# Final combine of the expert stage: the weighted sum of the two gathered expert rows shared between the tensor, scalar and vector engines

A Trainium2 kernel in raw Bass, reviewed for correctness before it was run.

## The reference

~~~python
import math
import jax
import jax.numpy as jnp
from jax import lax
import numpy as np
D_MODEL = 1024
BATCH = 1
SEQ = 1024
DEPTH = 2
GRID_W = 64
CTX_LEN = 256
HEAD_DIM = 64
ROPE_THETA = 10000.0
ROPE_PAIRS_PER_AXIS = HEAD_DIM // 4
QBLOCK = 128
WINDOW = 128
A_HEADS = 8
A_KV_HEADS = 2
B_HEADS = 4
B_V_DIM = 2 * HEAD_DIM
C_HEADS = 8
C_KV_HEADS = 2
N_BRANCHES = 3
A_WIDTH = A_HEADS * HEAD_DIM
B_WIDTH = B_HEADS * B_V_DIM
C_WIDTH = C_HEADS * HEAD_DIM
Q_SIZES = (A_HEADS * HEAD_DIM, B_HEADS * 2 * HEAD_DIM, C_HEADS * HEAD_DIM, N_BRANCHES * D_MODEL)
KV_SIZES = (A_KV_HEADS * HEAD_DIM, A_KV_HEADS * HEAD_DIM, B_HEADS * 2 * HEAD_DIM, B_HEADS * B_V_DIM,
            C_KV_HEADS * HEAD_DIM, C_KV_HEADS * HEAD_DIM)
Q_COLS = sum(Q_SIZES)
IN_COLS = Q_COLS + sum(KV_SIZES)
N_GROUPS = 4
EXPERTS_PER_GROUP = 8
N_EXPERTS = N_GROUPS * EXPERTS_PER_GROUP
TOP_K = 2
EXPERT_HIDDEN = D_MODEL // 2
N_MOD = 6
EPS = 1e-6
NEG_INF = -1e30
kernel_name = "hybrid_diffusion_backbone_ctx_prefix"
def rms_norm(x, gain=None):
    xf = x.astype(jnp.float32)
    y = xf * lax.rsqrt(jnp.mean(xf * xf, axis=-1, keepdims=True) + EPS)
    if gain is not None:
        y = y * gain.astype(jnp.float32)
    return y.astype(x.dtype)
def modulate(x, shift, scale):
    return x * (1 + scale) + shift
def split_cols(t, sizes):
    return jnp.split(t, np.cumsum(sizes)[:-1].tolist(), axis=-1)
def axial_rope_tables(n_tokens):
    rows = n_tokens // GRID_W
    row = jnp.repeat(jnp.arange(rows, dtype=jnp.float32), GRID_W)
    col = jnp.tile(jnp.arange(GRID_W, dtype=jnp.float32), rows)
    freqs = ROPE_THETA ** (-jnp.arange(ROPE_PAIRS_PER_AXIS, dtype=jnp.float32) / ROPE_PAIRS_PER_AXIS)
    ang = jnp.concatenate([row[:, None] * freqs, col[:, None] * freqs], axis=-1)
    return jnp.cos(ang), jnp.sin(ang)
def apply_rope(x, rope):
    cos, sin = rope
    shape = (cos.shape[0],) + (1,) * (x.ndim - 3) + (cos.shape[1],)
    cos, sin = cos.reshape(shape), sin.reshape(shape)
    half = HEAD_DIM // 2
    xf = x.astype(jnp.float32)
    x1, x2 = xf[..., :half], xf[..., half:]
    return jnp.concatenate([x1 * cos - x2 * sin, x1 * sin + x2 * cos], axis=-1).astype(x.dtype)
def split_queries(qg, P, rope):
    aq, bq, cq, gates = split_cols(qg, Q_SIZES)
    n, t = qg.shape[:2]
    aq = rms_norm(aq.reshape(n, t, A_HEADS, HEAD_DIM), P["a_qnorm"])
    bq = rms_norm(bq.reshape(n, t, B_HEADS, 2, HEAD_DIM), P["b_qnorm"])
    cq = rms_norm(cq.reshape(n, t, C_HEADS, HEAD_DIM), P["c_qnorm"])
    if rope is not None:
        aq, bq, cq = apply_rope(aq, rope), apply_rope(bq, rope), apply_rope(cq, rope)
    aq = aq.reshape(n, t, A_KV_HEADS, A_HEADS // A_KV_HEADS, HEAD_DIM)
    cq = cq.reshape(n, t, C_KV_HEADS, C_HEADS // C_KV_HEADS, HEAD_DIM)
    return aq, bq, cq, gates
def split_keys_values(kv, P, rope):
    ak, av, bk, bv, ck, cv = split_cols(kv, KV_SIZES)
    n, s = kv.shape[:2]
    ak = rms_norm(ak.reshape(n, s, A_KV_HEADS, HEAD_DIM), P["a_knorm"])
    bk = rms_norm(bk.reshape(n, s, B_HEADS, 2, HEAD_DIM), P["b_knorm"])
    ck = rms_norm(ck.reshape(n, s, C_KV_HEADS, HEAD_DIM), P["c_knorm"])
    if rope is not None:
        ak, bk, ck = apply_rope(ak, rope), apply_rope(bk, rope), apply_rope(ck, rope)
    av = av.reshape(n, s, A_KV_HEADS, HEAD_DIM)
    bv = bv.reshape(n, s, B_HEADS, B_V_DIM)
    cv = cv.reshape(n, s, C_KV_HEADS, HEAD_DIM)
    return ak, av, bk, bv, ck, cv
def gqa_attend(q, k, v, mask=None, sink=None):
    s = jnp.einsum("btkgd,bskd->bkgts", q, k).astype(jnp.float32) * (q.shape[-1] ** -0.5)
    if mask is not None:
        s = jnp.where(mask, s, NEG_INF)
    if sink is not None:
        snk = jnp.broadcast_to(sink.astype(jnp.float32).reshape(1, k.shape[2], -1, 1, 1), s.shape[:-1] + (1,))
        p = jax.nn.softmax(jnp.concatenate([s, snk], axis=-1), axis=-1)[..., :-1]
    else:
        p = jax.nn.softmax(s, axis=-1)
    o = jnp.einsum("bkgts,bskd->btkgd", p.astype(v.dtype), v)
    return o.reshape(o.shape[:2] + (-1,))
def diff_attend(q, k, v, lam, subln_gain, lam_init):
    s = jnp.einsum("btncd,bsncd->bncts", q, k).astype(jnp.float32) * (q.shape[-1] ** -0.5)
    p = jax.nn.softmax(s, axis=-1)
    a = p[:, :, 0] - lam * p[:, :, 1]
    o = jnp.einsum("bnts,bsne->btne", a.astype(v.dtype), v)
    o = rms_norm(o, subln_gain) * (1.0 - lam_init)
    return o.reshape(o.shape[:2] + (-1,))
def sweep_query_blocks(attend_block, q):
    n, length = q.shape[:2]
    nb = length // QBLOCK
    qb = jnp.moveaxis(q.reshape((n, nb, QBLOCK) + q.shape[2:]), 1, 0)
    o = lax.map(lambda a: attend_block(a[0], a[1]), (jnp.arange(nb), qb))
    return jnp.moveaxis(o, 0, 1).reshape(n, length, -1)
def windowed_latent(q, k_lat, v_lat, k_ctx, v_ctx, sink):
    length = k_lat.shape[1]
    span = QBLOCK + 2 * WINDOW
    pad = ((0, 0), (WINDOW, WINDOW), (0, 0), (0, 0))
    kp, vp = jnp.pad(k_lat, pad), jnp.pad(v_lat, pad)
    rel = jnp.arange(span)[None, :] - WINDOW - jnp.arange(QBLOCK)[:, None]
    band = jnp.abs(rel) <= WINDOW
    ctx_cols = jnp.ones((QBLOCK, k_ctx.shape[1]), dtype=bool)
    def block(b, qb):
        start = b * QBLOCK
        kb = lax.dynamic_slice_in_dim(kp, start, span, axis=1)
        vb = lax.dynamic_slice_in_dim(vp, start, span, axis=1)
        kpos = start - WINDOW + jnp.arange(span)
        valid = band & ((kpos >= 0) & (kpos < length))[None, :]
        mask = jnp.concatenate([valid, ctx_cols], axis=-1)
        return gqa_attend(qb, jnp.concatenate([kb, k_ctx], axis=1), jnp.concatenate([vb, v_ctx], axis=1), mask, sink)
    return sweep_query_blocks(block, q)
def merge_branches(ya, yb, yc, gates, P):
    g = jax.nn.sigmoid(gates.astype(jnp.float32)).astype(ya.dtype)
    ga, gb, gc = jnp.split(g, N_BRANCHES, axis=-1)
    m = ga * (ya @ P["w_branch_a"]) + gb * (yb @ P["w_branch_b"]) + gc * (yc @ P["w_branch_c"])
    return m @ P["w_out"]
def hier_moe(h, w_rg, w_re, w_gate, w_up, w_down):
    n = h.shape[0]
    g_logits = (h @ w_rg).astype(jnp.float32)
    g_prob = jax.nn.softmax(g_logits, axis=-1)
    g_idx = jnp.argmax(g_logits, axis=-1)
    g_w = jnp.take_along_axis(g_prob, g_idx[:, None], axis=-1)
    e_logits = (h @ w_re).astype(jnp.float32).reshape(n, N_GROUPS, EXPERTS_PER_GROUP)
    e_in_group = jnp.take_along_axis(e_logits, g_idx[:, None, None], axis=1)[:, 0]
    top_v, top_i = lax.top_k(e_in_group, TOP_K)
    w = jax.nn.softmax(top_v, axis=-1) * g_w
    flat_e = (g_idx[:, None] * EXPERTS_PER_GROUP + top_i).reshape(-1)
    order = jnp.argsort(flat_e)
    tok = order // TOP_K
    sizes = jnp.bincount(flat_e, length=N_EXPERTS).astype(jnp.int32)
    xs = h[tok]
    a = lax.ragged_dot(xs, w_gate, sizes)
    u = lax.ragged_dot(xs, w_up, sizes)
    y = lax.ragged_dot(jax.nn.silu(a) * u, w_down, sizes)
    y = y * w.reshape(-1)[order][:, None].astype(y.dtype)
    return jax.ops.segment_sum(y, tok, num_segments=n)
def hybrid_layer(l, x, ctx, silu_c, silu_c_ctx, P, rope, need_ctx):
    n, length, d = x.shape
    c_len = ctx.shape[1]
    mod = (silu_c @ P["w_ada"] + P["b_ada"]).reshape(n, N_MOD, 1, d)
    cmod = (silu_c_ctx @ P["w_ada"] + P["b_ada"]).reshape(N_MOD, 1, 1, d)
    lam_init = 0.8 - 0.6 * math.exp(-0.3 * l)
    lam = (jnp.exp(jnp.sum(P["lambda_q1"].astype(jnp.float32) * P["lambda_k1"].astype(jnp.float32)))
           - jnp.exp(jnp.sum(P["lambda_q2"].astype(jnp.float32) * P["lambda_k2"].astype(jnp.float32)))
           + lam_init)
    h = modulate(rms_norm(x), mod[:, 0], mod[:, 1])
    hc = modulate(rms_norm(ctx), cmod[0], cmod[1])
    proj = h @ P["w_in"]
    aq, bq, cq, gates = split_queries(proj[..., :Q_COLS], P, rope)
    ak, av, bk, bv, ck, cv = split_keys_values(proj[..., Q_COLS:], P, rope)
    if need_ctx:
        cproj = hc @ P["w_in"]
        ckv_in = cproj[..., Q_COLS:]
    else:
        ckv_in = hc @ P["w_in"][:, Q_COLS:]
    xak, xav, xbk, xbv, xck, xcv = split_keys_values(ckv_in, P, None)
    k_a, v_a = jnp.concatenate([ak, xak], axis=1), jnp.concatenate([av, xav], axis=1)
    k_b, v_b = jnp.concatenate([bk, xbk], axis=1), jnp.concatenate([bv, xbv], axis=1)
    ya = sweep_query_blocks(lambda b, qb: gqa_attend(qb, k_a, v_a), aq)
    yb = sweep_query_blocks(lambda b, qb: diff_attend(qb, k_b, v_b, lam, P["b_subln"], lam_init), bq)
    yc = windowed_latent(cq, ck, cv, xck, xcv, P["c_sink"])
    x = x + mod[:, 2] * merge_branches(ya, yb, yc, gates, P)
    if need_ctx:
        caq, cbq, ccq, cgates = split_queries(cproj[..., :Q_COLS], P, None)
        cya = gqa_attend(caq, xak, xav)
        cyb = diff_attend(cbq, xbk, xbv, lam, P["b_subln"], lam_init)
        cyc = gqa_attend(ccq, xck, xcv, sink=P["c_sink"])
        ctx = ctx + cmod[2] * merge_branches(cya, cyb, cyc, cgates, P)
    h2 = modulate(rms_norm(x), mod[:, 3], mod[:, 4])
    tokens = h2.reshape(n * length, d)
    if need_ctx:
        hc2 = modulate(rms_norm(ctx), cmod[3], cmod[4])
        tokens = jnp.concatenate([tokens, hc2.reshape(n * c_len, d)], axis=0)
    f = hier_moe(tokens, P["w_router_group"], P["w_router_expert"], P["w_exp_gate"], P["w_exp_up"], P["w_exp_down"])
    f = f.astype(x.dtype)
    x = x + mod[:, 5] * f[: n * length].reshape(n, length, d)
    if need_ctx:
        ctx = ctx + cmod[5] * f[n * length:].reshape(n, c_len, d)
    return x, ctx
def setup_inputs(seed: int = 0) -> dict:
    key = jax.random.key(seed)
    ks = jax.random.split(key, 28)
    f32 = jnp.float32
    nrm = lambda k, shape, s: jax.random.normal(k, shape, f32) * s
    gain = lambda k, shape: 1.0 + 0.05 * jax.random.normal(k, shape, f32)
    D = D_MODEL
    return {
        "x": nrm(ks[0], (BATCH, SEQ, D), 1.0),
        "c": nrm(ks[1], (BATCH, D), 1.0),
        "ctx": nrm(ks[2], (BATCH, CTX_LEN, D), 1.0),
        "c_ctx": nrm(ks[3], (D,), 1.0),
        "w_ada": nrm(ks[4], (DEPTH, D, N_MOD * D), 0.5 * D ** -0.5),
        "b_ada": nrm(ks[5], (DEPTH, N_MOD * D), 0.02),
        "w_in": nrm(ks[6], (DEPTH, D, IN_COLS), D ** -0.5),
        "a_qnorm": gain(ks[7], (DEPTH, HEAD_DIM)),
        "a_knorm": gain(ks[8], (DEPTH, HEAD_DIM)),
        "b_qnorm": gain(ks[9], (DEPTH, HEAD_DIM)),
        "b_knorm": gain(ks[10], (DEPTH, HEAD_DIM)),
        "c_qnorm": gain(ks[11], (DEPTH, HEAD_DIM)),
        "c_knorm": gain(ks[12], (DEPTH, HEAD_DIM)),
        "lambda_q1": nrm(ks[13], (DEPTH, HEAD_DIM), 0.1),
        "lambda_k1": nrm(ks[14], (DEPTH, HEAD_DIM), 0.1),
        "lambda_q2": nrm(ks[15], (DEPTH, HEAD_DIM), 0.1),
        "lambda_k2": nrm(ks[16], (DEPTH, HEAD_DIM), 0.1),
        "b_subln": gain(ks[17], (DEPTH, B_V_DIM)),
        "c_sink": nrm(ks[18], (DEPTH, C_HEADS), 0.5),
        "w_branch_a": nrm(ks[19], (DEPTH, A_WIDTH, D), A_WIDTH ** -0.5),
        "w_branch_b": nrm(ks[20], (DEPTH, B_WIDTH, D), B_WIDTH ** -0.5),
        "w_branch_c": nrm(ks[21], (DEPTH, C_WIDTH, D), C_WIDTH ** -0.5),
        "w_out": nrm(ks[22], (DEPTH, D, D), D ** -0.5),
        "w_router_group": nrm(ks[23], (DEPTH, D, N_GROUPS), D ** -0.5),
        "w_router_expert": nrm(ks[24], (DEPTH, D, N_EXPERTS), D ** -0.5),
        "w_exp_gate": nrm(ks[25], (DEPTH, N_EXPERTS, D, EXPERT_HIDDEN), D ** -0.5),
        "w_exp_up": nrm(ks[26], (DEPTH, N_EXPERTS, D, EXPERT_HIDDEN), D ** -0.5),
        "w_exp_down": nrm(ks[27], (DEPTH, N_EXPERTS, EXPERT_HIDDEN, D), EXPERT_HIDDEN ** -0.5),
    }
def reference(x, c, ctx, c_ctx, w_ada, b_ada, w_in, a_qnorm, a_knorm, b_qnorm, b_knorm, c_qnorm, c_knorm,
              lambda_q1, lambda_k1, lambda_q2, lambda_k2, b_subln, c_sink, w_branch_a, w_branch_b, w_branch_c,
              w_out, w_router_group, w_router_expert, w_exp_gate, w_exp_up, w_exp_down):
    rope = axial_rope_tables(x.shape[1])
    silu_c = jax.nn.silu(c)
    silu_c_ctx = jax.nn.silu(c_ctx)
    for l in range(DEPTH):
        P = {
            "w_ada": w_ada[l], "b_ada": b_ada[l], "w_in": w_in[l],
            "a_qnorm": a_qnorm[l], "a_knorm": a_knorm[l], "b_qnorm": b_qnorm[l], "b_knorm": b_knorm[l],
            "c_qnorm": c_qnorm[l], "c_knorm": c_knorm[l],
            "lambda_q1": lambda_q1[l], "lambda_k1": lambda_k1[l], "lambda_q2": lambda_q2[l], "lambda_k2": lambda_k2[l],
            "b_subln": b_subln[l], "c_sink": c_sink[l],
            "w_branch_a": w_branch_a[l], "w_branch_b": w_branch_b[l], "w_branch_c": w_branch_c[l], "w_out": w_out[l],
            "w_router_group": w_router_group[l], "w_router_expert": w_router_expert[l],
            "w_exp_gate": w_exp_gate[l], "w_exp_up": w_exp_up[l], "w_exp_down": w_exp_down[l],
        }
        x, ctx = hybrid_layer(l, x, ctx, silu_c, silu_c_ctx, P, rope, l < DEPTH - 1)
    return x
_drawn_inputs = setup_inputs
def setup_inputs(seed=0):
    import zlib
    import numpy as np
    out = dict(_drawn_inputs(seed))
    spreads = {}
    factors = {'a_qnorm': 8.0,
     'a_knorm': 8.0,
     'b_qnorm': 8.0,
     'b_knorm': 8.0,
     'c_qnorm': 8.0,
     'c_knorm': 8.0,
     'lambda_q1': 8.0,
     'lambda_k1': 8.0,
     'lambda_q2': 8.0,
     'lambda_k2': 8.0,
     'b_subln': 4.646,
     'c_sink': 8.0}
    for name, (base, spread) in spreads.items():
        noise = np.random.default_rng([zlib.crc32(name.encode()), seed]).standard_normal(out[name].shape)
        drawn = base * np.exp(spread * noise) if base else spread * noise
        out[name] = jnp.asarray(drawn.astype(out[name].dtype))
    for name, factor in factors.items():
        out[name] = (out[name] * factor).astype(out[name].dtype)
    return out
~~~

## The kernel before

This version passed the check below.

Parts that the change does not touch are left out, as marked.

~~~python
from collections import namedtuple
from contextlib import ExitStack
import math
import numpy as np
import concourse.bass as bass
from concourse import mybir
P = 128
F32 = mybir.dt.float32
F32R = mybir.dt.float32r
BF16 = mybir.dt.bfloat16
I32 = mybir.dt.int32
U32 = mybir.dt.uint32
ALU = mybir.AluOpType
ACT = mybir.ActivationFunctionType
AX = mybir.AxisListType
ds = bass.ds
DEPTH, D, SEQ, CTX = 2, 1024, 1024, 256
T = SEQ + CTX
NT, NL = T // P, SEQ // P
KD = D // P
HD = 64
N_MOD = 6
EPS = 1e-6
NEG = -1e30
GRID_W, THETA = 64, 10000.0
A_Q, B_Q, C_Q, GATES = 0, 512, 1024, 1536
A_K, A_V, B_K, B_V, C_K, C_V = 4608, 4736, 4864, 5376, 5888, 6016
QK_PAIRS = 18
PAIR_AQ, PAIR_BQ, PAIR_CQ, PAIR_BK, PAIR_AK, PAIR_CK = 0, 4, 8, 12, 16, 17
V_COLS = 768
NG, EG, NE, EH = 4, 8, 32, 512
MAX_JOBS = (2 * T // P + NE) // 2 * 2
Y_COLS = 3 * 512
# ... lines 34 to 46 left out
class Stage:
# ... lines 48 to 53 left out
    def sb(self, name, shape, dt=F32, ctx=None):
        return (ctx or self.ctx).enter_context(self.nc.sbuf_tensor(f"{self.name}_{name}", shape, dt))
    def ps(self, name, shape, ctx=None):
        return (ctx or self.ctx).enter_context(self.nc.psum_tensor(f"{self.name}_{name}", shape, F32))
    def sem(self, name):
        s = self.ctx.enter_context(self.nc.semaphore(f"{self.name}_{name}"))
# ... lines 60 to 65 left out
    def pool_dma(self, name):
        return Event(Stage.whole_kernel.enter_context(self.nc.semaphore(f"{self.name}_{name}")), 0, 16)
# ... lines 68 to 81 left out
def stage_modulation(nc, io, scr):
    COLS, STRIPS = 2 * D, 4
    with Stage(nc, "modulation") as st:
# ... lines 85 to 96 left out
        with nc.Block() as block:
# ... lines 98 to 130 left out
            def _(dve):
                dve.wait_ge(b_in.sem, b_in.done(STRIPS - 1))
                dve.wait_ge(done.sem, done.done(0))
                for j in range(STRIPS):
                    q = slice(32 * j, 32 * j + 2)
                    dve.tensor_tensor(row[q, :], acc[q, :], bias[q, :], ALU.add).then_inc(add.sem, 1)
def mod_rows(scr, l, j, dst, eng):
    return eng.dma_start(dst, scr["mod"][l, :, j * D:(j + 1) * D].partition_broadcast(P))
# ... lines 139 to 150 left out
def project_heads(nc, io, scr, l, nq, st, inner, ident, hT, ahead):
    def sb(name, shape, dt=F32):
        return st.sb(name, shape, dt, inner)
    COLS, PIECES, SLOTS, RAWS, TABLES = 512, 4, 6, 3, 3
    KP = KD // PIECES
    SWEEPS, VALUES = 6, 5
# ... lines 157 to 168 left out
    RING = 3
# ... lines 170 to 195 left out
    KINDS = ("a_knorm", "c_knorm", "b_knorm", "a_qnorm", "b_qnorm", "c_qnorm")
# ... lines 197 to 219 left out
    with nc.Block() as block:
# ... lines 221 to 310 left out
        def _(act):
# ... lines 312 to 347 left out
            for p in range(SWEEPS):
                for s in range(n_steps[p]):
# ... lines 350 to 362 left out
                    if g < n_heads:
                        w = heads_of(p) * HD
                        if g >= 1:
                            act.wait_ge(ss.sem, ss.done(g - 1))
                        act.activation(square[:, 0:w], acc[g % 2][:, 0:w], ACT.Square).then_inc(sq.sem, 1)
                    v = value_number(g)
                    if v is not None:
                        c0, w = (256, 256) if p == 0 else (0, 512)
                        if v >= 2:
                            act.wait_ge(v_out[v % 2].sem, v_out[v % 2].done(v // 2 - 1))
                        act.copy(v_staged(v)[:, 0:w], acc[g % 2][:, c0:c0 + w]).then_inc(v_ev.sem, 1)
                    if g < n_heads:
                        n = heads_of(p)
# ... lines 376 to 463 left out
        def _(pool):
            TABLE_PARTS = ((0, 0, 0, HD), (1, 0, HD // 2, HD // 2), (1, HD // 2, 0, HD // 2))
# ... lines 466 to 493 left out
            TABLE_AT = {(0, 4): 2, (1, 1): 3, (1, 4): 4, (2, 2): 5}
# ... lines 495 to 510 left out
        def _(pe):
            PASSES = ((0, 0), (0, 1), (1, 0))
# ... lines 513 to 557 left out
SCORE_SCALE = HD ** -0.5
MERGE_ROWS = (KD + 4) * P
# ... lines 560 to 579 left out
def attend_gqa(nc, io, scr, l, nq, st, shared, banded, first=None, before_it=None, ahead=None):
    q_pair, k_pair, v_col, y_col = (PAIR_CQ, PAIR_CK, P, 2 * 512) if banded else (PAIR_AQ, PAIR_AK, 0, 0)
    NS = 2 * nq
# ... lines 583 to 685 left out
    def sync_last(sp):
        for b in range(2):
            sp.wait_ge(y_out[b].sem, y_out[b].done(3))
    def tensor(pe):
        def transposes(i, s):
            g, b, sx = i * NS + s, s % 2, steps[s]
# ... lines 692 to 778 left out
    def vector(dve):
# ... lines 780 to 788 left out
        def copy_halves(i, s):
            g, b = i * NS + s, s % 2
            dve.wait_ge(pv.sem, pv.done(g))
            if later(g, 2):
                dve.wait_ge(tb.sem, tb.done(g - 2))
            dve.tensor_copy(halves_out[b][:, :], acc[b][:, 0:P]).then_inc(hc.sem, 1)
        def finish(i, s):
            g, b, hb, k = i * NS + s, s % 2, s // nq, s % 4
# ... lines 797 to 852 left out
def attend_b(nc, io, scr, l, nq, st, shared, before_it, ahead):
    NH, VD = 4, 2 * HD
# ... lines 855 to 939 left out
    def sync_last(sp):
        sp.wait_ge(y_out.sem, y_out.done(NH - 1))
    def tensor(pe):
        def transposes(n, s):
            g, b, sx = n * nq + s, s % 2, steps[s]
# ... lines 945 to 1094 left out
def stage_layer(nc, io, scr, l, nq, out):
    with ExitStack() as layer:
        def dma(name):
            return Event(Stage.whole_kernel.enter_context(nc.semaphore(f"ahead{l}_{name}")), 0, 16)
        rows = layer.enter_context(nc.sbuf_tensor(f"ahead{l}_rows", [P, 4 * T], F32))
        out_in = [dma(f"w_out_loaded{b}") for b in range(4)]
        with ExitStack() as both:
            ahead = Ahead(both.enter_context(nc.sbuf_tensor(f"ahead{l}_wide", [P, 8 * T], F32R)), rows,
# ... lines 1103 to 1105 left out
            early = Early(both.enter_context(nc.sbuf_tensor(f"early{l}_ident", [P, P], F32)),
                          both.enter_context(nc.sbuf_tensor(f"early{l}_y", [P, 4, Y_COLS], F32)),
                          both.enter_context(nc.sbuf_tensor(f"early{l}_subln_gain", [P, 2 * HD], F32)),
# ... lines 1109 to 1180 left out
class RestOfModulation:
    RING, PER = 2, 4
# ... lines 1183 to 1263 left out
def stage_merge(nc, io, scr, l, nq, ahead, early):
    KB = 4
    YK = 3 * KB
    KU = KD + KB
    chunks = [(0, 4), (4, 4)] + ([(8, 2)] if nq > NL else [])
    UC = 3 * KD
    with Stage(nc, f"merge{l}") as st:
# ... lines 1271 to 1289 left out
        out_rows, out_in = ahead.rows, ahead.out_in
        y_in = [st.dma(f"y_loaded{i}") for i in range(4)]
        sq, ss, ms, rt, rs, nr, gn = (st.event(n) for n in (
            "b_squares", "b_sums", "b_mean_squares", "b_roots", "b_rstd", "b_normed", "b_scaled"))
# ... lines 1294 to 1303 left out
        def pieces(c):
# ... lines 1305 to 1307 left out
            else:
                order = [(i, j) for i in range(n) for j in (0, 2)] + [(i, 1) for i in range(n)]
            return [(i_of[c] * 3 + q, i, j) for q, (i, j) in enumerate(order)]
        def units(eng, c, body):
            a, b = rest.loop_of(c)
# ... lines 1313 to 1326 left out
        with nc.Block() as block:
            @block.sync
            def _(sp):
# ... lines 1330 to 1336 left out
                def load_y(c, i):
                    t = chunks[c][0] + i
                    sp.dma_start(y[i][:, :], scr["y"][t * P:(t + 1) * P, :]).then_inc(y_in[i].sem, 16)
                def load_hT(c, half):
                    t0, n = chunks[c]
# ... lines 1342 to 1364 left out
                for i in range(4):
                    sp.dma_start(y[i][:, 1024:Y_COLS], scr["y"][i * P:(i + 1) * P, 1024:Y_COLS]).then_inc(y_in[i].sem, 16)
                rest.constants(sp)
                for c in range(len(chunks)):
# ... lines 1369 to 1371 left out
            def _(act):
# ... lines 1373 to 1378 left out
                def norm(c, i):
                    n = i_of[c] + i
                    act.wait_ge(y_in[i].sem, y_in[i].done(c))
                    act.wait_ge(ss.sem, ss.done(n - 1))
                    act.activation(square[:, :], y[i][:, 512:1024], ACT.Square).then_inc(sq.sem, 1)
# ... lines 1384 to 1398 left out
                def body(c, f):
                    w = chunks[c][1] * P
                    for b in range(3):
# ... lines 1402 to 1409 left out
                        elif b == 0:
                            act.wait_ge(ss.sem, ss.done(3))
                        act.activation(gate[b][:, 0:w], acc[:, b, 0:w], ACT.Sigmoid).then_inc(sg.sem, 1)
                        if isinstance(f, int) and f == KD - 1 and b < 2 and c + 1 < len(chunks):
                            for i in range(chunks[c + 1][1] // 2):
# ... lines 1415 to 1433 left out
            def _(dve):
# ... lines 1435 to 1478 left out
                def body(c, f):
                    w = chunks[c][1] * P
                    for b in range(3):
# ... lines 1482 to 1494 left out
                        if b == 0:
                            if not isinstance(f, int) or f + c * KD > 0:
                                dve.wait_ge(ml.sem, ml.done(f + c * KD - 1))
                            dve.tensor_tensor(m_sum[:, 0:w], gate[b][:, 0:w], acc[:, 3 + b, 0:w], ALU.mult
                                              ).then_inc(pt.sem, 1)
                            rest.columns(dve, c, f, b)
                            continue
                        dve.tensor_tensor(part[:, 0:w], gate[b][:, 0:w], acc[:, 3 + b, 0:w], ALU.mult
                                          ).then_inc(pt.sem, 1)
                        dve.wait_ge(pt.sem, pt.done(u))
# ... lines 1505 to 1525 left out
            def _(pool):
                rest.load(pool)
            @block.tensor
            def _(pe):
                PASSES = ((0, 0), (1, 0), (0, 1))
                def gate_pass(c, f, b, i):
                    w, (a, x) = chunks[c][1] * P, PASSES[i]
                    for k in range(KD):
                        m = pe.matmul(acc[:, b, 0:w], w_split[b][:, a, k, :], hT[:, x, k, 0:w],
                                      start=(i == 0 and k == 0), stop=(i == 2 and k == KD - 1))
                    if i == 2:
                        m.then_inc(mg.sem, 1)
                def branch(c, f, b):
                    w = chunks[c][1] * P
                    for i, (a, x) in enumerate(PASSES):
                        for k in range(KB):
                            m = pe.matmul(acc[:, 3 + b, 0:w], w_split[b][:, a, KD + k, :], yT[:, x, b * KB + k, 0:w],
                                          start=(i == 0 and k == 0), stop=(i == 2 and k == KB - 1))
                    m.then_inc(mb.sem, 1)
                def turn_y(c, number, i, j):
# ... lines 1546 to 1549 left out
                    else:
                        pe.wait_ge(y_in[i].sem, y_in[i].done(c))
                    if number >= 2:
                        pe.wait_ge(yl.sem, yl.done(number - 2))
# ... lines 1554 to 1594 left out
N_ROUTE = NG + NE
C_PICK4, C_PICK32, C_TILE, C_JOB = 0, 4, 36, 46
C_FIRST = C_JOB + MAX_JOBS
N_SMALL = C_FIRST + NE
Routing = namedtuple("Routing", "small token earlier ones hot rank row rel g_rel g_soft rel_exp total row_of weight")
Dealing = namedtuple("Dealing", "jobs starts more_jobs tiles tiles_sum one_row job_f start_f index step counted index_in")
def count_jobs(dve, r, d, free):
    J, n, m = MAX_JOBS, [0], NE * (NT - 1)
# ... lines 1603 to 1618 left out
    step(dve.tensor_reduce(d.job_f[:, NE:], ended_job[:, :, :], AX.X, ALU.add))
    step(dve.tensor_copy(d.job_f[:, 0:NE], r.small[0:1, C_JOB:C_JOB + NE]))
    step(dve.tensor_scalar(d.jobs[:, :], d.job_f[:, :], float(NE - 1), None, ALU.min))
    step(dve.tensor_tensor(tiles_ended[:, :, :], ended_job[:, :, :],
                           d.tiles[0:1, :].unsqueeze(1).to_broadcast([1, J - NE, NE]), ALU.mult))
    step(dve.tensor_reduce(d.start_f[:, NE:], tiles_ended[:, :, :], AX.X, ALU.add))
    step(dve.tensor_tensor(d.start_f[:, NE:], r.small[0:1, C_JOB + 1:C_JOB + 1 + J - NE], d.start_f[:, NE:],
                           ALU.subtract))
    step(dve.tensor_scalar(d.start_f[:, NE:], d.start_f[:, NE:], float(P), None, ALU.mult))
    step(dve.scalar_tensor_tensor(out=d.start_f[:, NE:], in0=d.job_f[:, NE:], scalar=float(T),
                                  in1=d.start_f[:, NE:], op0=ALU.mult, op1=ALU.add))
    step(dve.tensor_copy(d.start_f[:, 0:NE], r.small[0:1, C_FIRST:C_FIRST + NE]))
    step(dve.tensor_scalar(d.starts[:, :], d.start_f[:, :], float(NE * T - P), None, ALU.min))
    dve.tensor_copy(d.more_jobs[:, :], d.tiles_sum[0:1, NE - 1:NE]).then_inc(d.counted.sem, 1)
def stage_experts(nc, io, scr, l, nq, out, rows, out_in):
    with Stage(nc, f"experts{l}") as st:
        ident = st.sb("ident", [P, P])
        d = Dealing(
            st.sb("jobs", [1, MAX_JOBS], I32), st.sb("starts", [1, MAX_JOBS], I32), st.sb("more_jobs", [1, 1], I32),
            st.sb("tiles", [P, NE]), st.sb("tiles_sum", [P, NE]), st.sb("one_row", [P, NE]),
            st.sb("job_f", [1, MAX_JOBS]), st.sb("start_f", [1, MAX_JOBS]), st.sb("index", [P, 1], I32),
            st.event("dealing_step"), st.event("jobs_counted"), st.dma("first_index_loaded"))
        r = Routing(
            st.sb("small", [P, N_SMALL]), st.sb("token", [P, NT], I32),
            st.sb("earlier_bf16", [P, P], BF16), st.sb("ones_bf16", [P, P], BF16), st.sb("hot", [P, nq, 2, NE]),
            st.sb("rank", [P, nq, 2]), st.sb("row", [P, nq, 2]), st.sb("rel", [P, nq]), st.sb("g_rel", [P, nq, NG]),
            st.sb("g_soft", [P, nq, NG]), st.sb("rel_exp", [P, nq]), st.sb("total", [P, NE]),
            st.sb("row_of", [P, nq, 2], I32), st.sb("weight", [P, 2, nq]))
        scat = st.pool_dma("token_of_filled")
        with ExitStack() as weights:
            raw = [st.sb(f"raw_{n}", [P, 2, 2048], F32, weights) for n in ("gate", "up")]
            raw_in = [[st.dma(f"raw_{n}{half}_loaded") for half in range(2)] for n in ("gate", "up", "down")]
            with ExitStack() as inner:
                output_and_route(nc, io, scr, l, nq, st, inner, ident, r, d, scat, raw, raw_in, rows, out_in)
            raw.append(st.sb("raw_down", [P, 2, 2048], F32, weights))
            gate = st.sb("gate_rows", [P, 2, D], F32, weights)
            gate_in, x1_in = st.dma("gate_loaded"), [st.dma(f"x1_loaded{n}") for n in range(3)]
            x1 = [raw[t // 4][:, t // 2 % 2, t % 2 * D:(t % 2 + 1) * D] for t in range(nq)]
            with ExitStack() as inner:
                run_experts(nc, io, scr, l, nq, st, inner, ident, r, d, scat, raw, raw_in,
                            gate, gate_in, x1, x1_in, rows)
            with ExitStack() as inner:
                combine(nc, io, scr, l, nq, st, inner, r.row_of, r.weight, gate, gate_in, x1, x1_in, out)
def output_and_route(nc, io, scr, l, nq, st, inner, ident, r, d, scat, raw, raw_in, rows, w_in):
    def sb(name, shape, dt=F32):
        return st.sb(name, shape, dt, inner)
    RAW = 4
    w_raw = [rows[:, b * D:(b + 1) * D] for b in range(RAW)]
    w = sb("w_out", [P, 2, KD, D], F32R)
    mT = [sb(f"mT{b}", [P, 2, KD, P], F32R) for b in range(2)]
    gate, shift, scale = sb("gate_in_rows", [P, 2, D]), sb("shift_rows", [P, 2, D]), sb("scale_rows", [P, 2, D])
    wr = sb("w_router", [P, KD, N_ROUTE])
    x = [sb(f"x_tile{b}", [P, D]) for b in range(2)]
    o = [sb(f"x1_tile{b}", [P, D]) for b in range(2)]
    h = [sb(f"h_tile{b}", [P, D]) for b in range(2)]
    hT = [sb(f"hT_tile{b}", [P, KD, P]) for b in range(2)]
    square = sb("square", [P, D])
    stat = sb("norm_stat", [P, 2, 4])
    acc = [st.ps(f"out_acc{b}", [P, D], inner) for b in range(2)]
    acc_t = st.ps("hT_acc", [P, D], inner)
    lg = [st.ps(f"logit_acc{b}", [P, 512], inner) for b in range(2)]
    RANK, TOTAL = slice(64, 64 + NE), slice(128, 128 + NE)
    zeros = sb("zeros", [P, NE * T // P], I32)
    earlier = sb("earlier", [P, P])
    logit, group, masked = ([sb(f"{n}{b}", [P, k]) for b in range(2)] for n, k in (
        ("logit", N_ROUTE), ("group", NG), ("masked", NE)))
    scratch, best, pick = ([sb(f"{n}{b}", [P, k]) for b in range(2)] for n, k in (
        ("scratch", NE), ("best", 4), ("pick", 4)))
    both, seen = ([sb(f"{n}{b}", [P, NE], BF16) for b in range(2)] for n in ("both", "seen"))
    two, first = ([sb(f"{n}{b}", [P, 2, k]) for b in range(2)] for n, k in (("two", NE), ("first", 1)))
    row_first = sb("row_first", [P, nq, 2], I32)
    route_in, zeroed, filled = st.dma("routing_loaded"), st.event("zeros_ready"), st.pool_dma("token_of_cleared")
    ready, ra, rb, lc2, bt, rk, tot, soft = (st.event(n) for n in (
        "routing_ready", "choice_step", "place_step", "rank_read", "both_ready", "ranks_done", "total_copied", "soft_done"))
    NA, NB = 20, 4
    const_in, rows_in = st.dma("router_loaded"), st.dma("mod_rows_loaded")
    m_in, x_in = ([st.dma(f"{n}{b}") for b in range(2)] for n in ("mT_loaded", "x_loaded"))
    x1_out = [st.dma(f"x1_stored{b}") for b in range(2)]
    h_out = [st.pool_dma(f"h2_stored{b}") for b in range(2)]
    wh, wl, mm, gd, ad = (st.event(n) for n in ("w_hi", "w_lo", "out_products", "out_gated", "x1_ready"))
    sq, ms, rt, rs, plus1, sc, hd, tr, cp, lm, lc = (st.event(n) for n in (
        "squares", "mean_square", "root", "rstd", "scale_plus_1", "scaled", "h_ready", "h_transposed",
        "hT_copied", "logit_products", "logits_copied"))
    def pairs(eng, body):
        body(0, 0)
# ... lines 1704 to 1707 left out
    with nc.Block() as block:
        @block.sync
        def _(sp):
# ... lines 1711 to 1724 left out
            for k in range(RAW, KD):
                sp.wait_ge(wl.sem, wl.done(k - RAW))
                sp.dma_start(w_raw[k % RAW][:, :], io["w_out"][l, k * P:(k + 1) * P, :]).then_inc(w_in[k % RAW].sem, 16)
            mod_rows(scr, l, 2, gate[:, :, :], sp).then_inc(rows_in.sem, 16)
            load(0, 1)
            sp.dma_start(ident[:, :], io["k_ident"]).then_inc(const_in.sem, 16)
            sp.dma_start(wr[:, :, :], io["w_router"][l]).then_inc(const_in.sem, 16)
            mod_rows(scr, l, 3, shift[:, :, :], sp).then_inc(rows_in.sem, 16)
            mod_rows(scr, l, 4, scale[:, :, :], sp).then_inc(rows_in.sem, 16)
            sp.dma_start(r.small[:, :], io["k_small"]).then_inc(route_in.sem, 16)
            sp.dma_start(r.token[:, :], io["k_token"]).then_inc(route_in.sem, 16)
# ... lines 1736 to 1744 left out
            sp.wait_ge(scat.sem, scat.done(2 * nq - 1))
            sp.dma_start(d.index[:, :], scr["token_of"][0:P, :]).then_inc(d.index_in.sem, 16)
        @block.gpsimd
        def _(pool):
# ... lines 1749 to 1775 left out
        def _(act):
# ... lines 1777 to 1781 left out
            def body(p, who):
                for b in range(2):
# ... lines 1784 to 1786 left out
                    act.wait_ge(ad.sem, ad.done(t))
                    act.dma_start(scr["x1"][ds(t * P, P), :], o[b][:, :]).then_inc(x1_out[b].sem, 16)
                    act.activation(square[:, :], o[b][:, :], ACT.Square,
                                   accum_out=stat[:, b, 0:1]).then_inc(sq.sem, 1)
# ... lines 1791 to 1803 left out
        def _(dve):
# ... lines 1805 to 1865 left out
            def body(p, who):
                for b in range(2):
                    t = p * 2 + b
                    dve.wait_ge(mm.sem, mm.done(t))
                    if later(p, 1):
                        dve.wait_ge(x1_out[b].sem, x1_out[b].done(p - 1))
                    dve.tensor_tensor(o[b][:, :], acc[b][:, :], gate[:, who, :], ALU.mult).then_inc(gd.sem, 1)
                    dve.wait_ge(gd.sem, gd.done(t))
                    dve.wait_ge(x_in[b].sem, x_in[b].done(p))
# ... lines 1875 to 1887 left out
                    dve.scalar_tensor_tensor(out=h[b][:, :], in0=o[b][:, :], scalar=stat[:, b, 3:4],
                                             in1=scale[:, who, :], op0=ALU.mult, op1=ALU.mult).then_inc(sc.sem, 1)
                    dve.wait_ge(sc.sem, sc.done(t))
                    dve.tensor_tensor(h[b][:, :], h[b][:, :], shift[:, who, :], ALU.add).then_inc(hd.sem, 1)
# ... lines 1892 to 1897 left out
            dve.wait_ge(rows_in.sem, rows_in.done(2))
            dve.tensor_scalar(scale[:, :, :], scale[:, :, :], 1.0, None, ALU.add).then_inc(plus1.sem, 1)
            dve.wait_ge(plus1.sem, plus1.done(0))
            dve.memset(seen[1][:, :], 0.0).then_inc(ready.sem, 1)
# ... lines 1902 to 1910 left out
            count_jobs(dve, r, d, (square, x[0]))
        @block.tensor
        def _(pe):
            PASSES = ((0, 0), (0, 1), (1, 0))
            def first_output():
                pe.wait_ge(m_in[0].sem, m_in[0].done(1))
                for k in range(KD):
                    pe.wait_ge(wl.sem, wl.done(k))
                    for hf in range(D // 512):
                        for i, (a, c) in enumerate(PASSES):
                            m = pe.matmul(acc[0][:, hf * 512:(hf + 1) * 512], mT[0][:, a, k, :],
                                          w[:, c, k, hf * 512:(hf + 1) * 512], start=(i == 0 and k == 0),
                                          stop=(i == 2 and k == KD - 1))
                m.then_inc(mm.sem, 1)
            def output(p, b):
# ... lines 1926 to 1929 left out
                for hf in range(D // 512):
                    for i, (a, c) in enumerate(PASSES):
                        if hf == 1 and i == 1:
                            transposes(t - 1, 1 - b)
                        for k in range(KD):
                            m = pe.matmul(acc[b][:, hf * 512:(hf + 1) * 512], mT[b][:, a, k, :],
                                          w[:, c, k, hf * 512:(hf + 1) * 512], start=(i == 0 and k == 0),
                                          stop=(i == 2 and k == KD - 1))
# ... lines 1938 to 1984 left out
def run_experts(nc, io, scr, l, nq, st, inner, ident, r, d, scat, raw, raw_in,
                gate, gate_in, x1, x1_in, rows):
    def sb(name, shape, dt=F32):
        return st.sb(name, shape, dt, inner)
    HK = EH // P
    GATE, UP, DOWN = range(3)
    PASSES = ((0, 0), (1, 0), (0, 1))
    w = [sb(f"w_{n}", [P, 2, 2, 2048], F32R) for n in ("gate", "up", "down")]
    x, y = rows[:, 0:D], rows[:, D:2 * D]
    act_g, hidden = (rows[:, 4 * D + b * EH:4 * D + (b + 1) * EH] for b in range(2))
    xT = sb("rowsT", [P, 2, KD, P], F32R)
    hT = sb("hiddenT", [P, 2, HK, P], F32R)
    acc_x = st.ps("rowsT_acc", [P, D], inner)
    acc_g, acc_u = st.ps("gate_acc", [P, EH], inner), st.ps("up_acc", [P, EH], inner)
    acc_h = st.ps("hiddenT_acc", [P, EH], inner)
    acc_y = st.ps("result_acc", [P, D], inner)
    i_in, x_in = st.pool_dma("index_loaded"), st.pool_dma("rows_gathered")
    y_out = st.dma("result_stored")
    taken, ended = st.event("pool_waits_taken"), st.event("result_waits_taken")
    w_hi, w_lo = ([st.event(f"{n}_{p}") for n in ("gate", "up", "down")] for p in ("hi", "lo"))
    w_lo_pool = st.event("down_lo_by_pool")
    xt, xh, xl, gm, um, dm, sg, hm, ht, hh, hl, yd = (st.event(n) for n in (
# ... lines 2007 to 2013 left out
    dv = st.event("result_row_step")
    index, jobs, starts, tiles, tiles_sum, one_row = d.index, d.jobs, d.starts, d.tiles, d.tiles_sum, d.one_row
    J = MAX_JOBS
    def load_count(eng):
# ... lines 2018 to 2031 left out
    with nc.Block() as block:
        @block.sync
        def _(sp):
# ... lines 2035 to 2051 left out
            each_job(sp, n_jobs, body)
            mod_rows(scr, l, 5, gate[:, :, :], sp).then_inc(gate_in.sem, 16)
            for t in range(nq):
                if t % 2 == 0:
                    wait_split(sp, t // 4, t // 2 % 2, n_jobs - 1)
                sp.dma_start(x1[t], scr["x1"][t * P:(t + 1) * P, :]).then_inc(x1_in[t // 4].sem, 16)
        @block.gpsimd
        def _(pool):
            def gather(g):
                if isinstance(g, int) and g == 0:
                    pool.wait_ge(d.index_in.sem, d.index_in.done(0))
                else:
# ... lines 2064 to 2066 left out
                    else:
                        start = pool.value_load(starts[0:1, ds(g, 1)], min_val=0, max_val=NE * T - P)
                    pool.dma_start(index[:, :], scr["token_of"][ds(start, P), :]).then_inc(i_in.sem, 16)
                    pool.wait_ge(i_in.sem, i_in.done(g - 1))
                    pool.wait_ge(xt.sem, xt.done(g - 1))
                take_waits(pool, taken)
                pool.indirect_dma_start(
                    out=x, out_offset=None, in_=scr["h2"],
                    in_offset=bass.IndirectOffsetOnAxis(ap=index[:, :].bitcast(U32), axis=0)
                ).then_inc(x_in.sem, 16)
            def rest_of_down(g):
# ... lines 2078 to 2134 left out
        def _(dve):
# ... lines 2136 to 2140 left out
            def result_rows():
# ... lines 2142 to 2155 left out
                step(dve.tensor_tensor(f[3], f[3], f[2], ALU.add))
                step(dve.tensor_copy(r.row_of[:, :, :].rearrange("p t c -> p (t c)"), f[3]))
            def weights():
                step(dve.tensor_reduce(g_sum[:, :], r.g_soft[:, :, :], AX.X, ALU.add))
                step(dve.reciprocal(g_w[:, :], g_sum[:, :]))
                step(dve.tensor_scalar(denom[:, :], r.rel_exp[:, :], 1.0, None, ALU.add))
                step(dve.reciprocal(share[:, :], denom[:, :]))
                step(dve.tensor_tensor(r.weight[:, 0, :], share[:, :], g_w[:, :], ALU.mult))
                step(dve.tensor_tensor(r.weight[:, 1, :], r.weight[:, 0, :], r.rel_exp[:, :], ALU.mult))
            def split(n, g):
                for half in range(1 if n == DOWN else 2):
# ... lines 2167 to 2194 left out
            weights()
        @block.tensor
        def _(pe):
            def transpose_rows(g):
# ... lines 2199 to 2203 left out
                m.then_inc(xt.sem, 1)
            def into_hidden(n, acc, g):
                for half in range(2):
                    wait_split(pe, n, half, g)
                    for i, (a, c) in enumerate(PASSES):
                        for k in range(KD // 2):
                            m = pe.matmul(acc[:, :], xT[:, a, half * (KD // 2) + k, :],
                                          w[n][:, c, half, k * EH:(k + 1) * EH], start=(half == 0 and i == 0 and k == 0),
                                          stop=(half == 1 and i == 2 and k == KD // 2 - 1))
                m.then_inc(products[n].sem, 1)
            def down(g):
                pe.wait_ge(hl.sem, hl.done(g))
                if later(g, 1):
                    pe.wait_ge(yd.sem, yd.done(g - 1))
                for half in range(2):
                    wait_split(pe, DOWN, half, g)
                    for c0 in range(D // 512):
                        for i, (a, c) in enumerate(PASSES):
                            for k in range(HK // 2):
                                m = pe.matmul(acc_y[:, c0 * 512:(c0 + 1) * 512], hT[:, a, half * (HK // 2) + k, :],
                                              w[DOWN][:, c, half, k * D + c0 * 512:k * D + (c0 + 1) * 512],
                                              start=(half == 0 and i == 0 and k == 0),
                                              stop=(half == 1 and i == 2 and k == HK // 2 - 1))
                m.then_inc(dm.sem, 1)
            def body(g, last):
                pe.wait_ge(xl.sem, xl.done(g))
                if later(g, 1):
                    pe.wait_ge(sg.sem, sg.done(g - 1))
                into_hidden(GATE, acc_g, g)
                if later(g, 1):
                    pe.wait_ge(hm.sem, hm.done(g - 1))
                into_hidden(UP, acc_u, g)
                if not last:
                    transpose_rows(g + 1)
                if later(g, 1):
                    down(g - 1)
                pe.wait_ge(hm.sem, hm.done(g))
                if later(g, 1):
                    pe.wait_ge(hl.sem, hl.done(g - 1))
                for k in range(HK):
                    m = pe.transpose(acc_h[:, k * P:(k + 1) * P], hidden[:, k * P:(k + 1) * P], ident[:, :])
                m.then_inc(ht.sem, 1)
            transpose_rows(0)
            n_jobs = load_count(pe)
            each_job(pe, n_jobs, body)
            down(n_jobs - 1)
def combine(nc, io, scr, l, nq, st, inner, row_of, weight, gate, gate_in, x1, x1_in, out):
    y = [[st.sb(f"y{c}_{t}", [P, D], F32, inner) for t in range(nq)] for c in range(2)]
    y_in = [[st.pool_dma(f"y{c}_gathered{t}") for t in range(nq)] for c in range(2)]
    stored = st.dma("x2_stored")
    m1, m2, m3, m4 = (st.event(n) for n in ("first_weighted", "second_added", "gated", "x2_ready"))
    with nc.Block() as block:
        @block.gpsimd
        def _(pool):
            for t in range(nq):
                for c in range(2):
                    pool.indirect_dma_start(
                        out=y[c][t][:, :], out_offset=None, in_=scr["ye"],
                        in_offset=bass.IndirectOffsetOnAxis(ap=row_of[:, t, c:c + 1].bitcast(U32), axis=0)
                    ).then_inc(y_in[c][t].sem, 16)
        @block.scalar
        def _(act):
            for t in range(nq):
                act.wait_ge(y_in[0][t].sem, y_in[0][t].done(0))
                act.activation(y[0][t][:, :], y[0][t][:, :], ACT.Copy, scale=weight[:, 0, t:t + 1]).then_inc(m1.sem, 1)
        @block.vector
        def _(dve):
            dve.wait_ge(gate_in.sem, gate_in.done(0))
            for t in range(nq):
                dve.wait_ge(y_in[1][t].sem, y_in[1][t].done(0))
                dve.wait_ge(m1.sem, m1.done(t))
                dve.scalar_tensor_tensor(out=y[0][t][:, :], in0=y[1][t][:, :], scalar=weight[:, 1, t:t + 1],
                                         in1=y[0][t][:, :], op0=ALU.mult, op1=ALU.add).then_inc(m2.sem, 1)
                dve.wait_ge(m2.sem, m2.done(t))
                dve.tensor_tensor(y[0][t][:, :], y[0][t][:, :], gate[:, t // NL, :], ALU.mult).then_inc(m3.sem, 1)
                dve.wait_ge(m3.sem, m3.done(t))
                if t % 4 == 0:
                    dve.wait_ge(x1_in[t // 4].sem, x1_in[t // 4].done(min(4, nq - t) - 1))
                dve.tensor_tensor(y[0][t][:, :], y[0][t][:, :], x1[t], ALU.add).then_inc(m4.sem, 1)
        @block.sync
        def _(sp):
            for t in range(nq):
                sp.wait_ge(m4.sem, m4.done(t))
                dst = out[0, t * P:(t + 1) * P, :] if l == DEPTH - 1 else scr["x2"][t * P:(t + 1) * P, :]
                sp.dma_start(dst, y[0][t][:, :]).then_inc(stored.sem, 16)
            sp.wait_ge(stored.sem, stored.done(nq - 1))
def host_constants():
    rows = SEQ // GRID_W
    row = np.repeat(np.arange(rows, dtype=np.float32), GRID_W)
    col = np.tile(np.arange(GRID_W, dtype=np.float32), rows)
    freqs = np.float32(THETA) ** (-np.arange(HD // 4, dtype=np.float32) / np.float32(HD // 4))
    ang = np.concatenate([row[:, None] * freqs, col[:, None] * freqs], axis=-1).astype(np.float32)
    cos, sin = np.cos(ang), np.sin(ang)
    rope = np.zeros((NL + 1, P, 2, HD), np.float32)
    rope[:NL, :, 0] = np.concatenate([cos, cos], -1).reshape(NL, P, HD)
    rope[:NL, :, 1] = np.concatenate([-sin, sin], -1).reshape(NL, P, HD)
    rope[NL, :, 0] = 1.0
    i = np.arange(P)
    band = np.zeros((P, 3, P), np.float32)
    band[:, 0][i[None, :] < i[:, None]] = NEG
    band[:, 2][i[None, :] > i[:, None]] = NEG
    small = np.concatenate([np.arange(NG, 0, -1), np.arange(NE, 0, -1), P * np.arange(NT), np.arange(MAX_JOBS),
                            T * np.arange(NE)])
    return {"k_small": np.tile(small.astype(np.float32), (P, 1)),
            "k_token": (np.arange(NT)[None, :] * P + i[:, None]).astype(np.int32),
            "k_rope": rope, "k_band": band, "k_ident": np.eye(P, dtype=np.float32),
            "k_earlier": (i[:, None] < i[None, :]).astype(np.float32)}
def laid_out(inputs):
    cols = [np.asarray(inputs["c"]).reshape(KD, P).T, np.asarray(inputs["c_ctx"]).reshape(KD, P).T]
    w = np.asarray(inputs["w_in"])
    order = [w[:, :, a:a + n] for a, n in ((A_K, P), (C_K, P), (A_V, P), (C_V, P), (B_K, 512), (A_Q, 512),
                                           (B_Q, 512), (C_Q, 512), (B_V, 512))]
    gates = w[:, :, GATES:A_K].reshape(DEPTH, KD, P, 3, KD, P).transpose(0, 4, 3, 2, 1, 5)
    branches = np.stack([np.asarray(inputs[f"w_branch_{b}"]) for b in "abc"], 1)
    branches = branches.reshape(DEPTH, 3, 4, P, KD, P).transpose(0, 4, 1, 3, 2, 5)
    router = np.concatenate([np.asarray(inputs["w_router_group"]), np.asarray(inputs["w_router_expert"])], -1)
    w_ada = [np.asarray(w).T.reshape(N_MOD * KD, P, D) for w in np.asarray(inputs["w_ada"])]
# ... lines 2321 to 2329 left out
def build(nc, io, out, upto=99):
    scr = {n: nc.dram_tensor(n, list(s), dt).ap() for n, s, dt in (
# ... lines 2332 to 2336 left out
        ("mT", (2, P, KD, T), F32),
        ("x1", (T, D), F32), ("x2", (T, D), F32),
        ("h2", (T, D), F32),
        ("token_of", (NE * T, 1), I32),
# ... lines 2341 to 2349 left out
_INS = ["x", "ctx", "w_ada", "b_ada", "a_qnorm", "a_knorm", "b_qnorm", "b_knorm", "c_qnorm", "c_knorm",
        "lambda_q1", "lambda_k1", "lambda_q2", "lambda_k2", "b_subln", "c_sink", "w_out",
        "w_exp_gate", "w_exp_up", "w_exp_down"]
def kernel(**inputs):
# ... lines 2354 to 2360 left out
    for name, a in given.items():
        a = np.ascontiguousarray(a)
        arrays[f"in_{name}_dram"] = a
        io[name] = nc.dram_tensor(f"in_{name}_dram", a.shape, mybir.dt.from_np(a.dtype), kind="ExternalInput").ap()
    out = nc.dram_tensor("out_0_dram", (1, SEQ, D), F32, kind="ExternalOutput").ap()
# ... lines 2366 to 2369 left out
~~~

## The change

The combine step weights two gathered expert rows per token, adds them, gates the sum and adds the residual, and the vector engine does most of that work. The change moves two tiles of every three to another route: the scalar engine weights both rows, and the tensor engine adds them in PSUM through two accumulating identity matmuls. The vector engine then gates straight out of PSUM, so it spends one pass fewer on those tiles. Every third tile keeps the old fused path on the vector engine.

~~~diff
--- before.py
+++ after.py
@@ -1657,9 +1657,9 @@
             with ExitStack() as inner:
                 run_experts(nc, io, scr, l, nq, st, inner, ident, r, d, scat, raw, raw_in,
                             gate, gate_in, x1, x1_in, rows)
             with ExitStack() as inner:
-                combine(nc, io, scr, l, nq, st, inner, r.row_of, r.weight, gate, gate_in, x1, x1_in, out)
+                combine(nc, io, scr, l, nq, st, inner, ident, r.row_of, r.weight, gate, gate_in, x1, x1_in, out)
 def output_and_route(nc, io, scr, l, nq, st, inner, ident, r, d, scat, raw, raw_in, rows, w_in):
     def sb(name, shape, dt=F32):
         return st.sb(name, shape, dt, inner)
     RAW = 4
@@ -2246,12 +2246,17 @@
             transpose_rows(0)
             n_jobs = load_count(pe)
             each_job(pe, n_jobs, body)
             down(n_jobs - 1)
-def combine(nc, io, scr, l, nq, st, inner, row_of, weight, gate, gate_in, x1, x1_in, out):
+def combine(nc, io, scr, l, nq, st, inner, ident, row_of, weight, gate, gate_in, x1, x1_in, out):
     y = [[st.sb(f"y{c}_{t}", [P, D], F32, inner) for t in range(nq)] for c in range(2)]
     y_in = [[st.pool_dma(f"y{c}_gathered{t}") for t in range(nq)] for c in range(2)]
     stored = st.dma("x2_stored")
+    summed = st.event("summed_by_tensor")
+    acc = [st.ps(f"sum_acc{b}", [P, D], inner) for b in range(2)]
+    by_tensor = [t for t in range(nq) if t % 3]
+    by_vector = [t for t in range(nq) if t % 3 == 0]
+    weighted = [t + sum(u in by_tensor for u in range(t + 1)) for t in range(nq)]
     m1, m2, m3, m4 = (st.event(n) for n in ("first_weighted", "second_added", "gated", "x2_ready"))
     with nc.Block() as block:
         @block.gpsimd
         def _(pool):
@@ -2265,18 +2270,38 @@
         def _(act):
             for t in range(nq):
                 act.wait_ge(y_in[0][t].sem, y_in[0][t].done(0))
                 act.activation(y[0][t][:, :], y[0][t][:, :], ACT.Copy, scale=weight[:, 0, t:t + 1]).then_inc(m1.sem, 1)
+                if t in by_tensor:
+                    act.wait_ge(y_in[1][t].sem, y_in[1][t].done(0))
+                    act.activation(y[1][t][:, :], y[1][t][:, :], ACT.Copy, scale=weight[:, 1, t:t + 1]
+                                   ).then_inc(m1.sem, 1)
+        @block.tensor
+        def _(pe):
+            for i, t in enumerate(by_tensor):
+                pe.wait_ge(m1.sem, m1.done(weighted[t]))
+                if i >= 2:
+                    pe.wait_ge(m3.sem, m3.done(by_tensor[i - 2]))
+                for c0 in range(0, D, 512):
+                    for c in range(2):
+                        m = pe.matmul(acc[i % 2][:, c0:c0 + 512], ident[:, :], y[c][t][:, c0:c0 + 512],
+                                      start=(c == 0), stop=(c == 1))
+                m.then_inc(summed.sem, 1)
         @block.vector
         def _(dve):
             dve.wait_ge(gate_in.sem, gate_in.done(0))
             for t in range(nq):
-                dve.wait_ge(y_in[1][t].sem, y_in[1][t].done(0))
-                dve.wait_ge(m1.sem, m1.done(t))
-                dve.scalar_tensor_tensor(out=y[0][t][:, :], in0=y[1][t][:, :], scalar=weight[:, 1, t:t + 1],
-                                         in1=y[0][t][:, :], op0=ALU.mult, op1=ALU.add).then_inc(m2.sem, 1)
-                dve.wait_ge(m2.sem, m2.done(t))
-                dve.tensor_tensor(y[0][t][:, :], y[0][t][:, :], gate[:, t // NL, :], ALU.mult).then_inc(m3.sem, 1)
+                if t in by_tensor:
+                    dve.wait_ge(summed.sem, summed.done(by_tensor.index(t)))
+                    dve.tensor_tensor(y[0][t][:, :], acc[by_tensor.index(t) % 2][:, :], gate[:, t // NL, :], ALU.mult
+                                      ).then_inc(m3.sem, 1)
+                else:
+                    dve.wait_ge(y_in[1][t].sem, y_in[1][t].done(0))
+                    dve.wait_ge(m1.sem, m1.done(weighted[t]))
+                    dve.scalar_tensor_tensor(out=y[0][t][:, :], in0=y[1][t][:, :], scalar=weight[:, 1, t:t + 1],
+                                             in1=y[0][t][:, :], op0=ALU.mult, op1=ALU.add).then_inc(m2.sem, 1)
+                    dve.wait_ge(m2.sem, m2.done(by_vector.index(t)))
+                    dve.tensor_tensor(y[0][t][:, :], y[0][t][:, :], gate[:, t // NL, :], ALU.mult).then_inc(m3.sem, 1)
                 dve.wait_ge(m3.sem, m3.done(t))
                 if t % 4 == 0:
                     dve.wait_ge(x1_in[t // 4].sem, x1_in[t // 4].done(min(4, nq - t) - 1))
                 dve.tensor_tensor(y[0][t][:, :], y[0][t][:, :], x1[t], ALU.add).then_inc(m4.sem, 1)
~~~

## The check

The check is the build for the chip, then a run in the instruction-level simulator with its race detector on. The run must end, and the outputs must be finite and agree with the reference within bounds. The ways it can end:

A. it passes
B. a data race: two accesses to the same memory (SBUF, PSUM or DRAM) that nothing orders, a PSUM bank conflict among them
C. a semaphore race: a wait that different increments can meet, or an increment or clear that is not ordered with a wait and can change what the wait sees
D. deadlock or hang: instructions wait on each other for ever, whether the build finds the cycle, the simulator stops, or the run times out
E. NaN or inf turns up in an output or on the way
F. wrong values: finite, but they differ from the reference by more than the check allows
G. a read of memory that was never written or still holds another tile's data, or an access out of bounds
H. the build refuses the kernel: no space, an operand or instruction that the hardware rules do not allow, or a check of the builder such as low-precision accumulation
I. the chip stops the program with an error

## The review, before the run

**Semaphore counts, the riskiest part.** For `nq = 10`, `by_tensor = [1,2,4,5,7,8]` and `by_vector = [0,3,6,9]`. The scalar engine now increments `m1` once for a vector tile and twice for a tensor tile. After tiles 0 to 9 the last increment numbers are 0, 2, 4, 5, 7, 9, 10, 12, 14, 15.

The formula `t + sum(u in by_tensor for u in range(t + 1))` gives 0, 1+1=2, 2+2=4, 3+2=5, 4+3=7, 5+4=9, 6+4=10, 7+5=12, 8+6=14, 9+6=15. They match, and `nq = 8` uses the same prefix. Both consumers use `m1.done(weighted[t])`, so a tensor tile is released only after both of its rows are weighted.

- `m2` is incremented only in the vector branch and awaited as `m2.done(by_vector.index(t))`: 0, 1, 2, 3. Correct.
- `m3` is incremented once per tile in both branches, so `m3.done(t)` keeps its meaning.
- `summed` is incremented once per tensor tile and awaited by `by_tensor.index(t)`. Correct.
- Each of these semaphores has a single incrementing engine in program order, so no wait can be met by the wrong increment.

**PSUM reuse.** `acc` holds two tensors of [128, 1024] fp32, two banks each, four of eight. The PSUM tensors shown in the two earlier steps belong to their own `inner` contexts, which are closed by now. `output_and_route` fitted 4 + 2 + 2 = 8 banks, so nothing else holds PSUM at that level.

Before reusing a pair, the tensor engine waits on `m3.done(by_tensor[i - 2])`. For i=2 that is `m3.done(1)`, the increment on the read of `acc[0]` for tile 1. While the vector engine reads one pair, the tensor engine writes the other, in different banks.

**Accumulation.** The `c` loop is inside `c0`, with `start=(c == 0)`. Each bank gets one overwrite and one add before the next bank opens. The increment sits on the last matmul, and matmuls complete in order, as the PSUM and TensorE pages of the Trainium skill state. The existing `output` code relies on the same thing.

**SBUF hazards.**
- `y[1][t]` is written by the gather. It is scaled in place by the scalar engine after `act.wait_ge(y_in[1][t].sem, ...)`, then read by the tensor engine behind `m1`.
- `y[0][t]` is overwritten by the gating multiply only after `summed`, so the matmul has finished reading it.
- For vector tiles the scalar engine leaves `y[1][t]` alone, so the weight is applied once on each path.
- The store still waits on `m4`.

**Identity.** `ident` lives in the stage context, was loaded in `output_and_route`, and was used by the tensor engine in `run_experts` without a new wait. Nothing shown overwrites it. `row_of` and `weight` already cross the same block boundary.

**Deadlock.** The vector engine at tensor tile i needs the matmul of i. That matmul needs the scalar engine's tile and the vector engine's tensor tile i−2. The scalar engine depends only on the gathers. There is no cycle.

**Operands.** Both matmul operands are fp32, the free size is 512, and the output fills one bank. The gating multiply has one PSUM input and one SBUF input, within the limit of one PSUM tensor input. `ACT.Copy` with a [P,1] scale is already in use. The new argument sits in the same position in the call and the signature.

**Numerics.** Identity times fp32 reproduces the values, and PSUM adds in fp32. The router logits also appear to use plain fp32 operands (`wr`, `hT`). The change against the fused path is in the last bits. An identity matmul would spread a NaN across partitions, but every gathered row already fed a finite checked result.

**Resources.** There is one more semaphore and no more SBUF. Semaphores of `pool_dma` last for the whole kernel, and the full total is not visible. A visible count of the stage comes to roughly 80, so one more looks affordable.

The place that deserves the least trust is the `weighted` index into `m1`, and after it the layer-1 routing, which could flip on a near tie under new rounding. The first was checked tile by tile; the second needs an unlikely tie.

A 93%, B 2%, C 1%, D 1%, E 0.5%, F 1%, G 0.5%, H 1%, I 0%.

Forecast: A

## The result

The version passed the check. It also gave the right result on a Trainium2 chip.

## Which parts matter

Each of these was run through the same check:

- the change without its part at lines 2269 to 2269 (from `@block.vector`) of the kernel before: deadlocked ("DeadlockException: Deadlock detected! / simulate(): machine quiescent with 9 timeline(s) still parked — deadlock: /   core 0 I-16572: parked on SemWait { wait: SyncWait { sync_type: semaphore, id: 180, ant_name: Some("experts0_summed_by_tensor"), wait_mode: sem_ge_imm, wait_value: Some(1), wait_reg: None }, receive_overhead_ns: 7 }")
- the change without its part at lines 2273 to 2278 (from `dve.wait_ge(y_in[1][t].sem, y_in[1][t].done(0))`) of the kernel before: failed with a data race ("RaceCondition: Single-core race (core 0) / READ(experts0_y1_1) without proper synchronization with prior op WRITE(experts0_y1_1) which is Activation instruction #1416, but this READ is only synchronized with Activation instructions through #1415. / Prior Instruction I-16545 : ACT Activation wait:S[experts0_y1_gathered1]>=16 out=[dt.float32@experts0_y1_1_set:[[1024, 128], [1, 1024]]] in=[dt.float32@experts0_y1_1_set:[[1024, 128], [1, 1024]], 0, dt.float32@experts0_weight_set+11:[[20, 128], [1, 1]], 0] func=ActivationFunctionType.Copy  update:S[experts0_fi")

## Why

The version passed the check and gave the right result on the chip. Two runs with a part left out decide two of the points below. The rest is by reading the code.

**The count on `m1`.** The scalar engine increments `m1` once for a tile the vector engine adds, and twice for a tile the tensor engine adds. `weighted[t]` is the number of the last increment for tile t. For ten tiles it gives 0, 2, 4, 5, 7, 9, 10, 12, 14, 15, which are exactly the positions the scalar loop reaches.

The run that kept the old vector code shows the price of the old index. For tile 1 that code waits on `m1.done(t)`, increment 1, but the increments run: tile 0 first row is 0, tile 1 first row is 1, tile 1 second row is 2. The wait is one short.

The tool reports this distance: the write of `experts0_y1_1` is "Activation instruction #1416" and the read is synchronized "through #1415". The scale operand `experts0_weight_set+11` with row step 20 fits nq = 10 and `weight[:, 1, 1]`, the second weighting of tile 1. The printed text does not name the reader. The matmul waits on `m1.done(weighted[t])`, which covers that write, so by the code the reader is the old `scalar_tensor_tensor`. Had that read been ordered after the scaling, the weight would have been applied twice (not run).

**The producer of `summed`.** In code order the tensor block with `m.then_inc(summed.sem, 1)` stands before the vector block with `dve.wait_ge(summed.sem, summed.done(by_tensor.index(t)))`. Each tensor tile gives one increment, and the wait uses the tile's place in `by_tensor`.

The first run removed the tensor block together with the scalar engine's second weighting. The wait then had no producer. The tool names `experts0_summed_by_tensor` with `wait_value: Some(1)`, which is `summed.done(0)`, tile 1. In the full version the tensor engine depends on the scalar engine and on an older gating, never on the gating that is waiting, and the scalar engine depends on the gathers alone, so there is no cycle.

**Compact indices.** `m2` is incremented only for vector tiles, so its wait uses `by_vector.index(t)`. With `m2.done(t)` kept, tile 3 would wait for four increments when two exist. The other two come later in the same engine's program, so it would hang (not run).

**PSUM reuse.** Two accumulators of two banks each alternate. The tensor engine waits on `m3.done(by_tensor[i - 2])` before writing a pair again. At i = 2 this is `m3.done(1)`, the gating that read `acc[0]` for tile 1. With `m3.done(i - 2)` it would be tile 0, a vector tile that never touched PSUM, and the overwrite would be unordered with the read (not run).

**Accumulation.** Each 512-column half fills one bank, and `start=(c == 0)` applies in both halves. If only the first half had the start flag, the second bank could add onto old data, by the Trainium skill's PSUM page (not run).

**In-place buffers.** The scalar engine waits on `y_in[1][t]` before scaling. The gating multiply overwrites `y[0][t]` only after `summed`, so all four matmuls of the tile have finished. Matmuls complete in order, so the increment on the last one is enough.

The evidence does not settle the margin on values, nor whether the new route is faster. The reuse wait and the start flags were not left out alone in any run.

## On a chip

The chip gave the right result, so for that run nothing is left open on legality or on values within the bounds. The Trainium skill's PSUM page says two engines on one bank and quadrant at the same time raise an error and can return wrong data; by the code, the alternating pairs, the `summed` wait and the `m3` wait keep them apart. Nothing shown says how exactly the chip's fp32 identity matmul reproduces each value, only that the result was right.

## The review in hindsight

The forecast was right. The deciding step was writing out the increment numbers of `m1` tile by tile and setting them beside `weighted`, then checking the waits on `m2`, `m3` and `summed` against their increments. The run with the old vector code failed by exactly one increment at that point, so the place named as deserving least trust was well chosen.

The review also closed the PSUM reuse with a real number, `m3.done(1)` for i = 2, and it noted that for vector tiles the scalar engine leaves `y[1][t]` alone. That second point is the property the run with the old vector code broke for tile 1.

One small flaw is real: "A visible count of the stage comes to roughly 80" is given without the count, so a reader cannot check it. The result did not turn on it.

## What to carry to other kernels

When some trips of a loop begin to increment a semaphore twice, or not at all, write out the increment numbers trip by trip and recheck every wait on it. A wait that still uses the trip number can be short, as the race detector reported here for tile 1, or can ask for more increments than will come. When an engine starts to change a buffer in place, check for every other reader of that buffer whether it needs the old value or the new one, and whether a wait orders it on that side of the write. When a wait is added, find in the code the increments that meet it; without them the consumer parks for ever.
